# Two transformer blocks with sparse attention, convolution, cross-attention, feed-forward and routed experts

A Trainium2 kernel in raw Bass, and a series of changes to it. Each change is traced through the code, then its result is given.

Weights arrive as numbered units in a ring of four slots; Scalar rounds each unit into `w_hi`, Vector subtracts to get `w_lo`, and the Tensor engine multiplies the split halves in three matmuls and counts finished units in `unit_done`. In most of the kernel a PSUM bank is claimed by `take`, which waits until `bank_free` has reached the number of earlier claims, and whoever empties the bank raises that semaphore. The first attention runs over 16 heads: Tensor writes scores, Vector adds the bias and finds the maximum, Scalar exponentiates, the scaled probabilities are transposed, copied back to SBUF and multiplied with the values. The expert part runs 128 blocks in two parities: Scalar applies the activation, Vector multiplies by the routing weights, and the product is split into `h_hi` and `h_lo` for the down matmuls. All cross-engine order comes from explicit semaphore counts.

## The inputs

The reference program's inputs, by name, type and shape:

~~~text
x: float32 [1, 256, 1024]
mem: float32 [1, 256, 1024]
norm_mix_g: float32 [1, 1024]
w_in: float32 [1, 1024, 6704]
conv_dw_w: float32 [1, 31, 1024]
conv_dw_b: float32 [1, 1024]
conv_ln_g: float32 [1, 1024]
conv_ln_b: float32 [1, 1024]
conv_pw_w: float32 [1, 1024, 1024]
cmp_pos: float32 [1, 2, 32, 64]
cmp_w1: float32 [1, 2, 32, 64, 64]
cmp_w2: float32 [1, 2, 64, 64]
w_out: float32 [1, 1024, 1024]
norm_x_g: float32 [1, 1024]
xq_w: float32 [1, 1024, 1024]
xkv_w: float32 [1, 1024, 2048]
xo_w: float32 [1, 1024, 1024]
norm_ffn_g: float32 [1, 1024]
ffn_in_w: float32 [1, 1024, 5632]
ffn_out_w: float32 [1, 2816, 1024]
rel_bias: float32 [32, 16]
final_norm_g: float32 [1024]
norm1_g_2: float32 [1, 1024]
w_in_2: float32 [1, 1024, 2560]
ln_v_g_2: float32 [1, 512]
ln_v_b_2: float32 [1, 512]
w_spatial_2: float32 [1, 8, 128, 128]
b_spatial_2: float32 [1, 8, 128]
out_norm_a_g_2: float32 [1, 512]
out_norm_b_g_2: float32 [1, 512]
w_out_2: float32 [1, 1024, 1024]
norm2_g_2: float32 [1, 1024]
w_query_2: float32 [1, 1024, 2048]
sub_keys_2: float32 [1, 2, 128, 128]
expert_u_2: float32 [1, 16384, 1024]
expert_v_2: float32 [1, 16384, 1024]
final_norm_g_2: float32 [1024]
~~~

## The kernel

This version passes the check below. Parts that the changes do not touch are left out, as marked.

~~~python
from contextlib import ExitStack
import math
import numpy as np
import concourse.bass as bass
from concourse import mybir
F32 = mybir.dt.float32
F32R = mybir.dt.float32r
U32 = mybir.dt.uint32
ALU = mybir.AluOpType
ACT = mybir.ActivationFunctionType
AX = mybir.AxisListType.X
P = 128
S = 256
TT = S // P
D = 1024
KC = D // P
RING = 4
EPS = 1e-6
NEG = -1e30
MAX_FLOOR = -1e29
G, R, HD = 4, 4, 64
NH = G * R
CONV_W = 31
CMP_BLOCK, CMP_STRIDE = 32, 16
NCMP = (S - CMP_BLOCK) // CMP_STRIDE + 1
XH, XHD = 4, 256
FC = 22
H2, HD2 = 8, 64
PH, TOPK, NK = 8, 16, 128
NEXP = 128
STAGES = [("uconv", 16), ("q", 8), ("kc", 2), ("vc", 2), ("ks", 2), ("kw", 2), ("v", 4), ("gates", 1),
# ... lines 32 to 34 left out
FIRST, UNITS = {}, 0
# ... lines 36 to 39 left out
def build(nc, stream, xT_d, memT_d, cols_d, dw_d, onehot_d, relb_d, pos_d, w1_d, w2_d, ident_d, iota_d,
          lnv_d, rope_d, wsT_d, bs_d, lc_d, skT_d, fg_d, out_d):
    ctx = ExitStack()
    with ctx:
        def sb(name, shape, dt=F32):
            return ctx.enter_context(nc.sbuf_tensor(name, shape, dt))
        def sem(name):
            return ctx.enter_context(nc.semaphore(name))
# ... lines 48 to 66 left out
        def at(offset, *dims):
            n = int(np.prod(dims))
            v = arena[:, offset:offset + n]
            if len(dims) == 2:
                v = v.rearrange("p (a b) -> p a b", a=dims[0])
            elif len(dims) == 3:
                v = v.rearrange("p (a b c) -> p a b c", a=dims[0], b=dims[1])
            elif len(dims) == 4:
                v = v.rearrange("p (a b c d) -> p a b c d", a=dims[0], b=dims[1], c=dims[2])
            return v
# ... lines 77 to 81 left out
        kcT, vcT, ksT, kwT = (at(10240 + 512 * n, 2, S) for n in range(4))
        vrows = at(12288, TT, 512)
        gcon = at(13312, KC, S)
        gatt = at(15360, KC, S)
        bias = at(17408, NH, 384)
        w1 = [at(17408, CMP_BLOCK, P), at(23552, CMP_BLOCK, P)]
        z = [at(21504, CMP_BLOCK, 2, NCMP), at(22464, CMP_BLOCK, 2, NCMP)]
        kx = at(23552, KC, S)
        vx = at(25600, TT, D)
        vconv = at(27648, KC, CONV_W - 1 + S)
        prob = at(29936, 2, 800)
        dw = at(31536, KC, CONV_W)
        w2 = at(31784, 2, P)
        pos = at(32040, 2, CMP_BLOCK)
        cmid = at(32104, 2, 2 * NCMP)
        kcmp = at(32164, 2 * NCMP)
        gates = at(32194, 3, NH, TT)
        vcmp = at(32290, 2, P)
        mean = at(4096, S)
        onehot = at(6144, 512)
        relb = at(6656, NH)
        brow = at(6688, 512)
        pT = at(4096, 2, 2, 384)
        pcT = at(5632, 2, S)
        xprob = at(29936, 2, 512)
        xpT = at(4096, 2, 512)
        ua, va = at(6144, TT, 512), at(7168, TT, 512)
        q2, k2, v2 = (at(8192 + 1024 * n, TT, 512) for n in range(3))
        wsT = at(11264, 8, P)
        lnv = at(12288, 2, 512)
        rope = at(13312, TT, 2, 32)
        bs = at(13440, 8)
        stat = at(13448, 32)
        qk2T = at(13824, 2, 4, S)
        lc = at(15872, TT, S)
        mix = at(16384, 2, TT, 512)
        tmpA = at(18432, TT, 512)
        tmpB = at(19456, TT, 512)
# ... lines 120 to 122 left out
        qq = at(22528, 2 * PH, S)
        sc = at(26624, TT, 2 * PH, NK)
        rest = at(30720, 256)
        cand = at(6144, TT * PH, TOPK, TOPK)
# ... lines 127 to 143 left out
        bank = [ctx.enter_context(nc.psum_tensor(f"bank{b}", [P, 512], F32)) for b in range(8)]
        bias_d = nc.dram_tensor("bias_rows", [NH, P, 512], F32, kind="Internal")
# ... lines 146 to 217 left out
        U = FIRST
        (O_MIX, O_MEM, O_CONV, O_Y, O_X, O_XO, O_FFN, O_2, O_MIX2, O_PEER) = range(10)
        FIRST_USE = [U[n] for n in ("uconv", "xk", "pw", "wout", "xq", "xo", "ffn", "ua", "wout2", "wq2")]
        FROM_PSUM = (O_XO, O_MIX2)
        READY = [KC * (k + 1 - sum(f < k for f in FROM_PSUM)) for k in range(10)]
        uses, filled, base = [0] * 8, {}, {}
        def emptied(eng, name):
            b, n = filled[name]
            eng.wait_ge(bank_free[b], n)
# ... lines 227 to 229 left out
            def load(u, slot, guarded):
                if guarded:
                    sp.wait_ge(lo_ready, u - RING + 1)
                src = stream[u] if isinstance(u, int) else stream[bass.ds(u, 1)].rearrange("a p n -> p (a n)")
                sp.dma_start(raw[:, slot, :], src).then_inc(landed[slot], 16)
# ... lines 235 to 247 left out
        def _(pe):
            def take(b, name=None):
                if uses[b]:
                    pe.wait_ge(bank_free[b], uses[b])
                uses[b] += 1
                if name is not None:
                    filled[name] = (b, uses[b])
            def drained(*banks):
                for b in banks:
                    pe.wait_ge(bank_free[b], uses[b])
            def unit(u):
                pe.wait_ge(lo_ready, u + 1)
            def three(out, wh, wl, xh, xl, start, stop, **kw):
                pe.matmul(out, wh, xh, start=start, stop=False, **kw)
                pe.matmul(out, wh, xl, start=False, stop=False, **kw)
                return pe.matmul(out, wl, xh, start=False, stop=stop, **kw)
            def project_cols(u, b, name=None):
                s = u % RING
                unit(u)
                take(b, name)
                for c in range(KC):
                    c0 = slice(c * P, (c + 1) * P)
                    m = three(bank[b][:, 0:S], w_hi[:, s, c0], w_lo[:, s, c0], a_hi[:, c, :], a_lo[:, c, :],
                              c == 0, c == KC - 1)
                m.then_inc(unit_done, 1)
# ... lines 273 to 288 left out
            def operand(k):
                if k in FROM_PSUM:
                    drained(4, 5, 6, 7)
                else:
                    pe.wait_ge(opnd_ready, READY[k])
            def norm(k, ready=None):
                pe.wait_ge(norm_sq, k + 1)
                take(3, ("norm", k))
                for c in range(KC):
                    m = pe.matmul(bank[3][:, 0:S], ones[:], sq[:, c, :], start=c == 0, stop=c == KC - 1)
                m.then_inc(norm_sum, 1)
            pe.wait_ge(onehot_in, 32)
            take(2, "brow")
            pe.matmul(bank[2][0:NH, :], relb[0:32], onehot[0:32], start=True, stop=True).then_inc(brow_done, 1)
            pe.wait_ge(init, 2)
            norm(0)
# ... lines 305 to 328 left out
            for kv in range(2):
# ... lines 330 to 334 left out
                m.then_inc(cmp_h, 1)
            drained(0)
            take(2, "kcmp")
            pe.matmul(bank[2][:, 0:2 * NCMP], w2[:, 0, :], cmid[:, 0, :], start=True, stop=True).then_inc(cmp_o, 1)
            drained(1)
            take(3, "vcmp")
            for g2 in range(2):
                m = pe.matmul(bank[3][0:NCMP, g2 * P:(g2 + 1) * P], cmid[:, 1, g2 * NCMP:(g2 + 1) * NCMP], w2[:, 1, :],
                              start=True, stop=True)
            m.then_inc(cmp_o, 1)
            operand(O_MEM)
# ... lines 346 to 349 left out
            project_rows(U["xv"] + 4, 2, "xv1")
            drained(*range(8))
            def head(hh):
                c, s = hh // 2, hh % 2
                return c, slice(s * HD, (s + 1) * HD), 2 * (c // 4) + s, c // 4
            def nsa_scores(hh):
                c, r, g, gp = head(hh)
                for b, kT in enumerate((ksT, kwT)):
                    take(b, ("s", b, hh))
                    pe.matmul(bank[b][:, 0:P], qT[r, c, 0:P], kT[r, gp, 0:P], start=True, stop=True)
                    pe.matmul(bank[b][:, P:3 * P], qT[r, c, P:S], kT[r, gp, :], start=True, stop=True)
                b = 6 + hh % 2
                take(b, ("sc", hh))
                for t in range(TT):
                    m = pe.matmul(bank[b][:, 256 + t * NCMP:256 + (t + 1) * NCMP], qT[r, c, t * P:(t + 1) * P],
                                  kcmp[r, gp * NCMP:(gp + 1) * NCMP], start=True, stop=True)
                m.then_inc(scores, 1)
            def nsa_transposes(hh):
                s = hh % 2
                pe.wait_ge(scaled, hh + 1)
                for b in range(2):
                    take(2 + b, ("pT", b, hh))
                    for n, src in enumerate((0, 1, 2)):
                        pe.transpose(bank[2 + b][:, n * P:(n + 1) * P], prob[:, s, 384 * b + src * P:384 * b + (src + 1) * P], ident[:])
                for t in range(TT):
                    m = pe.transpose(bank[6 + s][0:NCMP, t * P:(t + 1) * P], prob[:, s, 768 + t * NCMP:768 + (t + 1) * NCMP], ident[:])
                m.then_inc(probsT, 1)
            def nsa_values(hh):
                c, r, g, gp = head(hh)
                s = hh % 2
                if s == 0:
                    take(4 + c % 2, ("o", c))
                o = bank[4 + c % 2]
                for name in (("pT", 0, hh), ("pT", 1, hh), ("sc", hh)):
                    emptied(pe, name)
                for b in range(2):
                    v0 = slice(b * 256 + g * HD, b * 256 + (g + 1) * HD)
                    pe.matmul(o[r, 0:S], vrows[:, 0, v0], pT[:, s, b, 0:S], start=b == 0, stop=False, skip_group_check=True)
                    pe.matmul(o[r, P:S], vrows[:, 1, v0], pT[:, s, b, S:S + P], start=False, stop=False, skip_group_check=True)
                pe.matmul(o[r, 0:S], vcmp[0:NCMP, gp, r], pcT[0:NCMP, s, :], start=False, stop=True,
                          skip_group_check=True).then_inc(attended, 1)
            nsa_scores(0)
            nsa_scores(1)
            nsa_transposes(0)
            for hh in range(NH):
                if hh + 2 < NH:
                    nsa_scores(hh + 2)
                if hh + 1 < NH:
                    nsa_transposes(hh + 1)
                nsa_values(hh)
            pe.wait_ge(taps, KC * CONV_W)
            take(0, "cmean")
            for c in range(KC):
                m = pe.matmul(bank[0][:, 0:S], ones[:], cacc[:, c, :], start=c == 0, stop=c == KC - 1)
            m.then_inc(conv_sum, 1)
            pe.wait_ge(conv_cent, 1)
            take(1, "cvar")
            for c in range(KC):
                m = pe.matmul(bank[1][:, 0:S], ones[:], hf[:, c, :], start=c == 0, stop=c == KC - 1)
            m.then_inc(conv_var, 1)
            for k, name in ((O_CONV, "pw"), (O_Y, "wout")):
                operand(k)
                for n in range(8):
                    project_cols(U[name] + n, 4 + cj % 4, (name, n))
# ... lines 414 to 419 left out
            def x_scores(h):
                take(h % 2, ("xs", h))
                for t in range(TT):
                    for k in range(2):
                        m = pe.matmul(bank[h % 2][:, t * S:(t + 1) * S], qT[:, 2 * h + k, t * P:(t + 1) * P],
                                      kx[:, 2 * h + k, :], start=k == 0, stop=k == 1)
                m.then_inc(xs, 1)
            drained(4, 5, 6, 7)
            x_scores(0)
            for h in range(XH):
# ... lines 430 to 432 left out
                pe.wait_ge(xs_scaled, h + 1)
                take(2 + s, ("xpt", h))
                for kt in range(2):
                    for t in range(TT):
# ... lines 437 to 460 left out
            def ffn_up(u, slot, b, free):
                pe.wait_ge(lo_ready, u + 1)
                if free is not None:
                    pe.wait_ge(bank_free[b], free)
                for c in range(KC):
                    c0 = slice(c * P, (c + 1) * P)
                    m = three(bank[b][:, 0:S], w_hi[:, slot, c0], w_lo[:, slot, c0], a_hi[:, c, :], a_lo[:, c, :],
                              c == 0, c == KC - 1)
                m.then_inc(unit_done, 1)
            def ffn_down(u, slot, f, par, last=False):
                pe.wait_ge(lo_ready, u + 1)
                pe.wait_ge(hid_ready, f + 1)
                for c in range(KC):
                    c0 = slice(c * P, (c + 1) * P)
                    m = three(bank[c // 2][:, (c % 2) * S:(c % 2 + 1) * S], w_hi[:, slot, c0], w_lo[:, slot, c0],
                              h_hi[:, par, :], h_lo[:, par, :], False, last, skip_group_check=True)
                m.then_inc(unit_done, 1)
# ... lines 478 to 520 left out
            def scores2(h):
                r, c, b = slice((h % 2) * HD2, (h % 2 + 1) * HD2), h // 2, h % 2
                take(b, ("s2", h))
                for t in range(TT):
                    m = pe.matmul(bank[b][:, t * S:(t + 1) * S], qk2T[r, 0, c, t * P:(t + 1) * P], qk2T[r, 1, c, :],
                                  start=True, stop=True)
                m.then_inc(s2, 1)
# ... lines 528 to 606 left out
            def expert_up(u, slot, b, free):
                pe.wait_ge(lo_ready, u + 1)
                pe.wait_ge(bank_free[b], free)
                for c in range(KC):
                    c0 = slice(c * P, (c + 1) * P)
                    m = three(bank[b][:, 0:S], w_hi[:, slot, c0], w_lo[:, slot, c0], a_hi[:, c, :], a_lo[:, c, :],
                              c == 0, c == KC - 1)
                m.then_inc(unit_done, 1)
            def expert_down(u, slot, n, par, last=False):
                pe.wait_ge(lo_ready, u + 1)
                pe.wait_ge(ehid_ready, n + 1)
# ... lines 618 to 642 left out
        def _(pool):
# ... lines 644 to 662 left out
            pool.wait_ge(brow_sb, 1)
            pool.dma_start(bias_d.ap(), brow[0:NH].unsqueeze(1).to_broadcast([NH, P, 512])).then_inc(brow_out, 16)
            pool.wait_ge(brow_out, 16)
            pool.wait_ge(opnd_ready, READY[O_MIX])
# ... lines 667 to 698 left out
        def _(act):
            rounded, seq = [0], [0]
            def hi(u, slot):
                act.wait_ge(landed[slot], (u - slot) * (16 // RING) + 16)
                if not isinstance(u, int) or u >= RING:
                    act.wait_ge(unit_done, u - RING + 1)
                act.activation(w_hi[:, slot, :], raw[:, slot, :], ACT.Copy).then_inc(hi_ready, 1)
            def hi_to(n):
                for u in range(rounded[0], min(n, UNITS)):
                    hi(u, u % RING)
                rounded[0] = max(rounded[0], n)
            def after(ins):
                ins.then_inc(act_seq, 1)
                seq[0] += 1
                act.wait_ge(act_seq, seq[0])
            def from_unit(u):
                hi_to(u + RING)
                act.wait_ge(unit_done, u + 1)
            def copy_cols(name, n, dst, scale=1.0, func=ACT.Copy):
                from_unit(U[name] + n)
                b, _ = filled[(name, n)]
                act.activation(dst, bank[b][:, 0:S], func, scale=scale).then_inc(bank_free[b], 1)
            def copy_rows(name, first, dst, scale=1.0, func=ACT.Copy):
                from_unit(first + 3)
                for t in range(TT):
                    b, _ = filled[(name, t)]
                    act.activation(dst[t], bank[b][:, :], func, scale=scale).then_inc(bank_free[b], 1)
            def norm(k):
                act.wait_ge(norm_sum, k + 1)
                if k:
                    act.wait_ge(norm_out, KC * k)
                act.activation(std[:], bank[3][:, 0:S], ACT.Sqrt, bias=eps[:, 0:1]).then_inc(bank_free[3], 1)
            def operand(k, source, ready, first=0, scale=None):
                hi_to(FIRST_USE[k] + RING - 1)
                act.wait_ge(unit_done, FIRST_USE[k]) if FIRST_USE[k] else None
                for c in range(KC):
                    ready(c)
                    act.activation(a_hi[:, c, :], source(c), ACT.Copy, scale=1.0 if scale is None else scale(c))\
                       .then_inc(opnd_hi, 1)
            def normed_operand(k, n):
                operand(k, lambda c: hf[:, c, :], lambda c: act.wait_ge(norm_out, KC * n + c + 1))
            def row_std(v, n):
                act.wait_ge(stat_ready, n)
                act.activation(v, v, ACT.Sqrt, bias=eps[:, 0:1]).then_inc(stat_std, 1)
            hi_to(RING)
            act.wait_ge(brow_done, 1)
            act.activation(brow[0:NH, 0:S], bank[2][0:NH, 0:S], ACT.Copy).then_inc(bank_free[2], 1)
            act.wait_ge(init, 2)
            norm(0)
# ... lines 748 to 757 left out
            for name, dst in (("kc", kcT), ("vc", vcT), ("ks", ksT), ("kw", kwT)):
                for j in range(2):
                    copy_cols(name, j, dst[:, j, :])
            copy_rows("v", U["v"], [vrows[:, t, :] for t in range(TT)])
            from_unit(U["gates"])
            for t in range(TT):
                b, _ = filled[("gates", t)]
                act.activation(gates[:, :, :, t], bank[b][:, 0:3 * NH].rearrange("p (b h) -> p b h", b=3), ACT.Sigmoid)\
                   .then_inc(bank_free[b], 1)
            for name, dst in (("gconv", gcon), ("gattn", gatt)):
                for j in range(8):
                    copy_cols(name, j, dst[:, j, :], func=ACT.Sigmoid)
# ... lines 770 to 772 left out
            act.wait_ge(cmp_o, 1)
            act.activation(kcmp, bank[2][:, 0:2 * NCMP], ACT.Copy).then_inc(bank_free[2], 1)
            act.wait_ge(cmp_o, 2)
            act.activation(vcmp[0:NCMP], bank[3][0:NCMP, 0:2 * P].rearrange("p (a b) -> p a b", a=2), ACT.Copy)\
               .then_inc(bank_free[3], 1)
            operand(O_MEM, lambda c: hf[:, c, :], lambda c: act.wait_ge(mem_in, 16))
            for j in range(8):
                copy_cols("xk", j, kx[:, j, :])
            for half in range(2):
                copy_rows(f"xv{half}", U["xv"] + 4 * half, [vx[:, t, half * 512:(half + 1) * 512] for t in range(TT)])
            def nsa_exp(hh):
                s = hh % 2
                act.wait_ge(biased, hh + 1)
                for b in range(3):
                    for t in range(TT):
                        n0, n1 = [(0, P), (P, 384)][t] if b < 2 else (t * NCMP, (t + 1) * NCMP)
                        v = prob[:, s, 384 * b + n0:384 * b + n1]
                        k = 2 * b + t
                        ins = act.activation(v, v, ACT.Exp, bias=mx[:, s, k:k + 1], accum_out=sums[:, s, k:k + 1])
                ins.then_inc(exped, 1)
            nsa_exp(0)
            nsa_exp(1)
            for hh in range(NH):
                act.wait_ge(probsT, hh + 1)
                if hh >= 2:
                    act.wait_ge(attended, hh - 1)
                act.activation(pT[:, hh % 2, 0, :], bank[2][:, 0:384], ACT.Copy).then_inc(bank_free[2], 1)
                if hh + 2 < NH:
                    nsa_exp(hh + 2)
            act.wait_ge(conv_var, 1)
            act.activation(std[:], bank[1][:, 0:S], ACT.Sqrt, bias=eps[:, 0:1]).then_inc(bank_free[1], 1)
            for c in range(KC):
                act.wait_ge(conv_ln, c + 1)
                act.activation(sq[:, c, :], hf[:, c, :], ACT.Silu, bias=cols[:, CONV_LNB, c:c + 1]).then_inc(conv_act, 1)
            operand(O_CONV, lambda c: sq[:, c, :], lambda c: act.wait_ge(conv_act, c + 1))
            hi_to(U["wout"] + RING - 1)
            operand(O_Y, lambda c: hf[:, c, :], lambda c: act.wait_ge(y_ready, c + 1))
            hi_to(U["xq"] + RING - 1)
            norm(1)
            normed_operand(O_X, 1)
            for j in range(8):
                copy_cols("xq", j, qT[:, j, :], scale=XHD ** -0.5)
            def x_exp(h):
                s = h % 2
                act.wait_ge(xs_max, h + 1)
                if h >= 2:
                    act.wait_ge(xpt, h - 1)
                for t in range(TT):
                    ins = act.activation(xprob[:, s, t * S:(t + 1) * S], bank[s][:, t * S:(t + 1) * S], ACT.Exp,
                                         bias=mx[:, s, t:t + 1], accum_out=sums[:, s, t:t + 1])
                ins.then_inc(bank_free[s], 1)
            hi_to(U["xo"] + RING - 1)
            x_exp(0)
            for h in range(XH):
# ... lines 827 to 830 left out
                if h >= 2:
                    act.wait_ge(xo_done, 2 * (h - 1))
                act.activation(xpT[:, s, :], bank[2 + s][:, :], ACT.Copy).then_inc(bank_free[2 + s], 1)
                for k in range(2):
                    c = 2 * h + k
                    act.wait_ge(xo_done, c + 1)
                    b, _ = filled[("xo_in", c)]
                    act.activation(a_hi[:, c, :], bank[b][:, 0:S], ACT.Copy).then_inc(opnd_hi, 1)
            hi_to(U["ffn"] + RING - 1)
            norm(2)
            normed_operand(O_FFN, 2)
            u0 = U["ffn"]
            def ffn_act(u, k, par, f, n):
                b = 4 + 2 * par
                act.wait_ge(unit_done, u + 1)
                if f is not None:
                    act.wait_ge(hid_ready, f)
                act.activation(act2[:, par, :], bank[b][:, 0:S], ACT.Silu).then_inc(bank_free[b], 1)
            def ffn_hi(par, n, k):
                act.wait_ge(bank_free[5 + 2 * par], n)
                act.activation(h_hi[:, par, :], act2[:, par, :], ACT.Copy).then_inc(hid_hi, 1)
            n0 = base["ffn"]
            hi(u0 + RING - 1, (u0 + RING - 1) % RING)
# ... lines 854 to 881 left out
            for n in range(2):
                for half in range(2):
                    act.wait_ge(qk_t, 2 * n + half + 1)
                    act.activation(qk2T[:, n, 2 * half:2 * half + 2, :].rearrange("p a b -> p (a b)"), bank[6 + half][:, :],
                                   ACT.Copy).then_inc(bank_free[6 + half], 1)
            def exp2(h):
                s = h % 2
                act.wait_ge(s2_biased, h + 1)
                for t in range(TT):
                    v = prob2[:, s, t * S:(t + 1) * S]
                    ins = act.activation(v, v, ACT.Exp, bias=mx[:, s, t:t + 1], accum_out=sums[:, s, t:t + 1])
                ins.then_inc(s2_exp, 1)
            exp2(0)
            for h in range(H2):
# ... lines 896 to 899 left out
                if h >= 2:
                    act.wait_ge(o2, h - 1)
                act.activation(pT2[:, s, :], bank[2 + s][:, :], ACT.Copy).then_inc(bank_free[2 + s], 1)
            row_std(stat[:, 4:8], TT + 1)
            for c in range(KC):
                act.wait_ge(mix_t, c + 1)
                b, _ = filled[("mixT", c)]
                act.activation(a_hi[:, c, :], bank[b][:, 0:S], ACT.Copy, scale=cols[:, G_OUT2, c:c + 1]).then_inc(opnd_hi, 1)
            hi_to(U["wq2"] + RING - 1)
            norm(5)
# ... lines 910 to 912 left out
            for t in range(TT):
                for n in range(4):
                    act.wait_ge(sk_s, 4 * t + n + 1)
                    b, _ = filled[("sk", t, n)]
                    act.activation(sc[:, t, 4 * n:4 * n + 4, :].rearrange("p a b -> p (a b)"), bank[b][:, :], ACT.Copy)\
                       .then_inc(bank_free[b], 1)
            act.wait_ge(c_sub, 1)
            act.activation(pick[:, 2, :, :], pick[:, 2, :, :], ACT.Exp).then_inc(c_exp, 1)
            for t in range(TT):
                act.wait_ge(route_t, t + 1)
                act.activation(routeT[:, :, t * P:(t + 1) * P], bank[4 + t][:, 0:384].rearrange("p (a b) -> p a b", a=3), ACT.Copy)\
                   .then_inc(bank_free[4 + t], 1)
            with act.Fori(0, S // 8) as i:
                for q in range(2):
                    act.wait_ge(wall_ps, i * 4 + (2 + 2 * q + 2))
                    act.activation(wall[:, :, bass.ds(i * 8 + 4 * q, 4)].rearrange("p i t -> p t i"),
                                   bank[4 + q][:, :].rearrange("p (t i) -> p t i", t=4), ACT.Copy).then_inc(bank_free[4 + q], 1)
            u0 = U["experts"]
            n0 = base["experts"]
            def expert_gelu(u, par, n):
                act.wait_ge(unit_done, u + 1)
                if n is not None:
                    act.wait_ge(ehid_ready, n)
                act.activation(act2[:, par, :], bank[4 + par][:, 0:S], ACT.Gelu_apprx_tanh).then_inc(bank_free[4 + par], 1)
            def expert_hi(par, n):
                act.wait_ge(prod_e, n + 1)
                act.activation(h_hi[:, par, :], act2[:, par, :], ACT.Copy).then_inc(ehid_hi, 1)
            hi_to(u0 + RING - 1)
            expert_gelu(u0, 0, None)
            hi(u0 + 3, (u0 + 3) % RING)
            expert_hi(0, 0)
            with act.Fori(0, NEXP // 2 - 1) as i:
                for k in range(2):
                    u, par = u0 + 1 + 2 * k, (k + 1) % 2
                    hi(i * 4 + (u + 3), (u + 3) % RING)
                    expert_gelu(i * 4 + u, par, i * 2 + (k + 1))
                    hi(i * 4 + (u + 4), (u + 4) % RING)
                    expert_hi(par, i * 2 + (1 + k))
            n = NEXP - 1
            u = u0 + 1 + 2 * (n - 1)
            expert_gelu(u, 1, n)
            expert_hi(1, n)
            row_std(sums[:, 0, 0:TT], TT + 2)
        @block.vector
        def _(dve):
            split_done, seq = [0], [0]
            def lo(u, slot):
                dve.wait_ge(hi_ready, u + 1)
                dve.tensor_tensor(w_lo[:, slot, :], raw[:, slot, :], w_hi[:, slot, :].bitcast(F32), ALU.subtract)\
                   .then_inc(lo_ready, 1)
            def lo_to(n):
                for u in range(split_done[0], min(n, UNITS)):
                    lo(u, u % RING)
                split_done[0] = max(split_done[0], n)
            def after(ins):
                ins.then_inc(dve_seq, 1)
                seq[0] += 1
                dve.wait_ge(dve_seq, seq[0])
            def from_unit(u):
                lo_to(u + RING)
                dve.wait_ge(unit_done, u + 1)
            def squares(k, n):
                dve.tensor_tensor(sq, xT, xT, ALU.mult).then_inc(norm_sq, 1)
            def rstd(b_name):
                emptied(dve, b_name)
                after(dve.reciprocal(std[:], std[:]))
            def normed(n, gain, dst):
                rstd(("norm", n))
                for c in range(KC):
                    dve.scalar_tensor_tensor(dst[:, c, :], xT[:, c, :], cols[:, gain, c:c + 1], std[:], ALU.mult, ALU.mult)\
                       .then_inc(norm_out, 1)
            def operand_rest(k, source):
                lo_to(FIRST_USE[k] + RING - 1)
                h0 = KC * k
                for c in range(KC):
                    dve.wait_ge(opnd_hi, h0 + c + 1)
                    dve.tensor_tensor(a_lo[:, c, :], source(c), a_hi[:, c, :].bitcast(F32), ALU.subtract)\
                       .then_inc(opnd_ready, 1)
            def residual(name):
                for j in range(KC):
                    from_unit(U[name] + j)
                    b, _ = filled[(name, j)]
                    dve.tensor_tensor(xT[:, j, :], bank[b][:, 0:S], xT[:, j, :], ALU.add).then_inc(bank_free[b], 1)
                for j in range(KC):
                    emptied(dve, (name, j))
# ... lines 998 to 1000 left out
            dve.wait_ge(onehot_in, 32)
            dve.memset(brow[0:NH, S:2 * S], NEG).then_inc(brow_sb, 1)
            dve.wait_ge(consts_in, 48)
            normed(0, G_MIX, hf)
# ... lines 1005 to 1015 left out
            def tap(n):
                k, c = n // KC, n % KC
                v, w = vconv[:, c, k:k + S], dw[:, c, k:k + 1]
                if k == 0:
                    ins = dve.tensor_scalar(cacc[:, c, :], v, w, cols[:, CONV_B, c:c + 1], ALU.mult, ALU.add)
                else:
                    dve.wait_ge(taps, n - KC + 1)
                    ins = dve.scalar_tensor_tensor(cacc[:, c, :], v, w, cacc[:, c, :], ALU.mult, ALU.add)
                ins.then_inc(taps, 1)
            first, last = U["q"], U["pw"]
            for u in range(first, last):
                if u == U["v"]:
                    for kv, (name, off) in enumerate((("kc", 10240), ("vc", 10752))):
                        for j in range(2):
                            emptied(dve, (name, j))
                        if kv == 0:
                            dve.wait_ge(w1_in, 16 * 12)
# ... lines 1033 to 1040 left out
            for t in range(TT):
                emptied(dve, ("gates", t))
            emptied(dve, ("gattn", 7))
            dve.wait_ge(bias_in, 16 * NH)
            def nsa_bias(hh):
                s = hh % 2
                dve.wait_ge(scores, hh + 1)
                if hh >= 2:
                    dve.wait_ge(probsT, hh - 1)
                for b in range(2):
                    for t in range(TT):
                        n0, n1 = ((0, P), (P, 384))[t]
                        ins = dve.tensor_tensor_reduce(prob[:, s, 384 * b + n0:384 * b + n1], bank[b][:, n0:n1],
                                                       bias[:, hh, P:S] if t == 0 else bias[:, hh, 0:S], 1.0, MAX_FLOOR,
                                                       ALU.add, ALU.max, mx[:, s, 2 * b + t:2 * b + t + 1])
                    ins.then_inc(bank_free[b], 1)
                for t in range(TT):
                    j0 = CMP_BLOCK - 1 + P * (1 - t)
                    ins = dve.tensor_tensor_reduce(prob[:, s, 768 + t * NCMP:768 + (t + 1) * NCMP],
                                                   bank[6 + s][:, S + t * NCMP:S + (t + 1) * NCMP],
                                                   bias[:, hh, j0:j0 + CMP_STRIDE * (NCMP - 1) + 1:CMP_STRIDE], 1.0, MAX_FLOOR,
                                                   ALU.add, ALU.max, mx[:, s, 4 + t:5 + t])
                after(ins)
                for b in range(2):
                    emptied(dve, ("s", b, hh))
                dve.tensor_scalar(mx[:, s, :], mx[:, s, :], -1.0, None, ALU.mult).then_inc(biased, 1)
            def nsa_scale(hh):
                s = hh % 2
                dve.wait_ge(exped, hh + 1)
                after(dve.tensor_scalar(rinv[:, s, :], sums[:, s, :], 1e-30, None, ALU.max))
                after(dve.reciprocal(rinv[:, s, :], rinv[:, s, :]))
                r3 = rinv[:, s, :].rearrange("p (b t) -> p b t", b=3)
                dve.tensor_tensor(r3, r3, gates[:, :, hh, :], ALU.mult).then_inc(scale_ready, 1)
            def nsa_gated(c):
                dve.wait_ge(attended, 2 * c + 2)
                b, _ = filled[("o", c)]
                dve.tensor_tensor(gatt[:, c, :], bank[b][:, 0:S], gatt[:, c, :], ALU.mult).then_inc(bank_free[b], 1)
            nsa_bias(0)
            nsa_scale(0)
            nsa_bias(1)
            for hh in range(NH):
                s = hh % 2
                if hh + 1 < NH:
                    nsa_scale(hh + 1)
                dve.wait_ge(probsT, hh + 1)
                if hh >= 2:
                    dve.wait_ge(attended, hh - 1)
                dve.tensor_copy(pcT[0:NCMP, s, :], bank[6 + s][0:NCMP, 0:S]).then_inc(bank_free[6 + s], 1)
                dve.tensor_copy(pT[:, s, 1, :], bank[3][:, 0:384]).then_inc(bank_free[3], 1)
                if hh + 2 < NH:
                    nsa_bias(hh + 2)
                if s == 0 and hh:
                    nsa_gated(hh // 2 - 1)
            nsa_gated(KC - 1)
            dve.wait_ge(conv_sum, 1)
            dve.wait_ge(taps, KC * CONV_W)
            dve.tensor_tensor(cacc, cacc, bank[0][:, 0:S].unsqueeze(1).to_broadcast([P, KC, S]), ALU.subtract)\
               .then_inc(bank_free[0], 1)
            emptied(dve, "cmean")
            dve.tensor_tensor(hf, cacc, cacc, ALU.mult).then_inc(conv_cent, 1)
            dve.wait_ge(conv_var, 1)
            rstd("cvar")
            for c in range(KC):
                dve.scalar_tensor_tensor(hf[:, c, :], cacc[:, c, :], cols[:, CONV_LNG, c:c + 1], std[:], ALU.mult, ALU.mult)\
                   .then_inc(conv_ln, 1)
            operand_rest(O_CONV, lambda c: sq[:, c, :])
            for j in range(KC):
                from_unit(U["pw"] + j) if j < KC - 1 else (lo_to(U["wout"] + RING - 1), dve.wait_ge(unit_done, U["wout"]))
                b, _ = filled[("pw", j)]
                dve.tensor_tensor(cacc[:, j, :], bank[b][:, 0:S], gcon[:, j, :], ALU.mult).then_inc(bank_free[b], 1)
                emptied(dve, ("pw", j))
                if j == 0:
                    dve.wait_ge(conv_act, KC)
                    emptied(dve, ("o", KC - 1))
                    emptied(dve, ("o", KC - 2))
                dve.tensor_tensor(hf[:, j, :], cacc[:, j, :], gatt[:, j, :], ALU.add).then_inc(y_ready, 1)
            operand_rest(O_Y, lambda c: hf[:, c, :])
            residual("wout")
# ... lines 1119 to 1121 left out
            def x_max(h):
                s = h % 2
                dve.wait_ge(xs, h + 1)
                after(dve.tensor_reduce(mx[:, s, 0:TT], bank[s][:, :].rearrange("p (a b) -> p a b", a=TT), AX, ALU.max))
                dve.tensor_scalar(mx[:, s, 0:TT], mx[:, s, 0:TT], -1.0, None, ALU.mult).then_inc(xs_max, 1)
            lo_to(U["xo"] + RING - 1)
            x_max(0)
# ... lines 1129 to 1147 left out
            def ffn_product(u, par, n):
                dve.wait_ge(unit_done, u + 2)
                dve.wait_ge(bank_free[4 + 2 * par], n)
                dve.tensor_tensor(act2[:, par, :], bank[5 + 2 * par][:, 0:S], act2[:, par, :], ALU.mult)\
                   .then_inc(bank_free[5 + 2 * par], 1)
            def hidden_rest(par, hi_sem, ready, n):
                dve.wait_ge(hi_sem, n)
                dve.tensor_tensor(h_lo[:, par, :], act2[:, par, :], h_hi[:, par, :].bitcast(F32), ALU.subtract)\
                   .then_inc(ready, 1)
# ... lines 1157 to 1235 left out
            def bias2(h):
# ... lines 1237 to 1244 left out
                emptied(dve, ("s2", h))
                dve.tensor_scalar(mx[:, s, 0:TT], mx[:, s, 0:TT], -1.0, None, ALU.mult).then_inc(s2_biased, 1)
            bias2(0)
            for h in range(H2):
# ... lines 1249 to 1286 left out
            def top16(x, values, places, spare):
                after(dve.max(values[:, 0:8], x))
                dve.max_index(places[:, 0:8], values[:, 0:8], x)
                after(dve.match_replace(spare, values[:, 0:8], x, -3.4e38))
                after(dve.max(values[:, 8:16], spare))
                after(dve.max_index(places[:, 8:16], values[:, 8:16], spare))
# ... lines 1293 to 1329 left out
                        def r(n):
                            return routeT[:, n, bass.ds(i * 8 + (2 * pair + k), 1)]
# ... lines 1332 to 1335 left out
            def expert_product(par, tile, n, done):
                dve.wait_ge(bank_free[4 + par], n)
                w = wall[:, bass.ds(tile, 1), :].rearrange("p a t -> p (a t)")
                dve.tensor_tensor(act2[:, par, :], act2[:, par, :], w, ALU.mult).then_inc(prod_e, 1)
# ... lines 1340 to 1369 left out
def c_units(w):
    k, n = w.shape
    return w.reshape(KC, P, n // P, P).transpose(2, 1, 0, 3).reshape(n // P, P, D)
def r_units(w):
    return w.reshape(4, 2, P, 512).transpose(0, 2, 1, 3).reshape(4, P, D)
def chunks(v):
    return np.ascontiguousarray(v.reshape(KC, P, -1).transpose(1, 0, 2))
def distance_buckets():
    n = np.arange(S)
    nf = np.maximum(n, 1).astype(np.float32)
    large = 16 + (np.log(nf / np.float32(16)) / np.float32(math.log(8)) * np.float32(16)).astype(np.int32)
    return np.where(n < 16, n, np.minimum(large, 31))
def kernel(**inputs):
    import concourse.bacc as bacc
    from concourse.bass_utils import run_bass_kernel_spmd
    a = {k: np.asarray(v) for k, v in inputs.items()}
    heads = [(2 * gp + g) * R + r for gp in range(2) for r in range(R) for g in range(2)]
    feats = np.concatenate([np.arange(h * HD, (h + 1) * HD) for h in heads])
    w = a["w_in"][0]
    cut = np.cumsum([2 * D, NH * HD] + [G * HD] * 6 + [3 * NH, D, D])
    wu, wq, wkc, wvc, wks, wvs, wkw, wvw, wg, wgc, wga = np.split(w, cut[:-1], axis=1)
    glu = np.stack([wu[:, :D].reshape(D, KC, P), wu[:, D:].reshape(D, KC, P)], axis=2).reshape(D, 2 * D)
    wg = wg.reshape(D, 3, NH)[:, [1, 2, 0]][:, :, heads].reshape(D, 3 * NH)
    gates = np.concatenate([wg, np.zeros((D, P - 3 * NH), np.float32)], axis=1)
    xkv, fin, fout = a["xkv_w"][0], a["ffn_in_w"][0], a["ffn_out_w"][0]
    F = FC * P
    fa, fb, fd = c_units(fin[:, :F]), c_units(fin[:, F:]), fout.reshape(FC, P, D)
    ffn = [fa[0], fb[0]]
    for f in range(1, FC):
        ffn += [fa[f], fb[f], fd[f - 1]]
    ffn.append(fd[FC - 1])
    w2i = a["w_in_2"][0]
    eu = a["expert_u_2"][0].reshape(NEXP, P, KC, P).transpose(0, 3, 2, 1).reshape(NEXP, P, D)
    ev = a["expert_v_2"][0].reshape(NEXP, P, D)
    experts = [eu[0]]
    for n in range(1, NEXP):
        experts += [eu[n], ev[n - 1]]
    experts.append(ev[NEXP - 1])
# ... lines 1408 to 1420 left out
    onehot[distance_buckets()[S - 1 - m], m] = 1.0
    q, k = np.arange(S)[:, None], np.arange(S)[None, :]
    seen = (np.abs(q - k) <= 64).astype(int) + ((q - k) % 4 == 0) + ((q - k) % 16 == 0)
    lc = np.where(seen > 0, np.log(np.maximum(seen, 1)), NEG).astype(np.float32).reshape(TT, P, S).transpose(1, 0, 2)
    inv = (1.0 / (np.float32(10000.0) ** (np.arange(0, HD2, 2, dtype=np.float32) / np.float32(HD2)))).astype(np.float32)
    ang = np.arange(S, dtype=np.float32)[:, None] * inv[None, :]
    rope = np.stack([np.cos(ang), np.sin(ang)], axis=1).astype(np.float32).reshape(TT, P, 2, 32).transpose(1, 0, 2, 3)
    host = {
        "stream": stream, "xT": chunks(a["x"][0].T), "memT": chunks(a["mem"][0].T), "cols": cols,
        "dw": chunks(a["conv_dw_w"][0].T), "onehot": onehot, "relb": a["rel_bias"][:, heads],
        "pos": a["cmp_pos"][0].transpose(0, 2, 1), "w1": a["cmp_w1"][0].transpose(0, 2, 1, 3), "w2": a["cmp_w2"][0],
        "ident": np.eye(P, dtype=np.float32), "iota": np.tile(np.arange(P, dtype=np.float32), (P, 1)),
# ... lines 1433 to 1438 left out
    for name, v in host.items():
        arrays[f"in_{name}"] = np.ascontiguousarray(v)
        args.append(nc.dram_tensor(f"in_{name}", v.shape, F32, kind="ExternalInput").ap())
    out = nc.dram_tensor("out_rows", (S, D), F32, kind="ExternalOutput").ap()
# ... lines 1443 to 1446 left out
~~~

## The check

Each version is built for the chip and then run in the instruction-level simulator with its race detector on. The run must end, and the outputs must be finite and agree with the reference within bounds. A version can fail by a data race (a PSUM bank conflict among them), a semaphore race, a deadlock, NaN or inf, wrong values, a read of memory that it has not written, or a refusal by the build. The simulator fills memory that was never written with NaN and refuses most reads of bytes that still belong to an earlier tile.

## Change 1, to the kernel above

~~~diff
--- before.py
+++ after.py
@@ -389,13 +389,10 @@
                 pe.matmul(o[r, 0:S], vcmp[0:NCMP, gp, r], pcT[0:NCMP, s, :], start=False, stop=True,
                           skip_group_check=True).then_inc(attended, 1)
             nsa_scores(0)
-            nsa_scores(1)
-            nsa_transposes(0)
             for hh in range(NH):
-                if hh + 2 < NH:
-                    nsa_scores(hh + 2)
                 if hh + 1 < NH:
-                    nsa_transposes(hh + 1)
+                    nsa_scores(hh + 1)
+                nsa_transposes(hh)
                 nsa_values(hh)
             pe.wait_ge(taps, KC * CONV_W)
             take(0, "cmean")
~~~

The PE attention loop now issues `nsa_scores` one head ahead instead of two and runs `nsa_transposes(hh)` directly before `nsa_values(hh)`, leaving the other engines' loops unchanged. Two things are to be checked: whether every wait in `nsa_bias(hh + 2)`, `nsa_exp(hh + 2)` and `nsa_scale(hh + 1)` can be met in the new PE order, and whether each `take` of banks 0 to 3 and 6 to 7 still follows that bank's last read.

PE issues `nsa_scores(hh + 1)`, then `nsa_transposes(hh)`, then `nsa_values(hh)`, and the last awaits head hh's copies. On Scalar that copy stands behind `nsa_exp(hh + 1)`, on Vector behind `nsa_scale(hh + 1)`; both rest on `nsa_bias(hh + 1)` and so on scores PE has already issued. `nsa_bias(hh + 2)` awaits `probsT` at hh + 1 and `scores` at hh + 3. It and `nsa_exp(hh + 2)` follow the copies in their loops, so `nsa_values(hh)` completes without them, and PE supplies `nsa_scores(hh + 2)` next. The copies' `attended` count of hh - 1 asks only for heads through hh - 2. Every wait can be met.

`take` waits for as many `bank_free` increments as there were earlier takes. Banks 0 and 1 get one take per head and one increment in `nsa_bias`; banks 2 and 3 one take and one copy. Banks 6 and 7 are taken in `nsa_scores` and freed by the `pcT` copy, which follows the bias read on Vector. So `nsa_scores(hh + 1)` waits for head hh - 1's copy, whose `probsT` count hh came one PE iteration earlier. Each take follows the last read.

Verdict: it passes the check.

Result: the version passed the check.

## Change 2, on top of change 1

~~~diff
--- before.py
+++ after.py
@@ -101,7 +101,7 @@
         onehot = at(6144, 512)
         relb = at(6656, NH)
         brow = at(6688, 512)
-        pT = at(4096, 2, 2, 384)
+        pT = at(4096, 2, 768)
         pcT = at(5632, 2, S)
         xprob = at(29936, 2, 512)
         xpT = at(4096, 2, 512)
@@ -368,7 +368,7 @@
                 s = hh % 2
                 pe.wait_ge(scaled, hh + 1)
                 for b in range(2):
-                    take(2 + b, ("pT", b, hh))
+                    take(2 + b)
                     for n, src in enumerate((0, 1, 2)):
                         pe.transpose(bank[2 + b][:, n * P:(n + 1) * P], prob[:, s, 384 * b + src * P:384 * b + (src + 1) * P], ident[:])
                 for t in range(TT):
@@ -380,12 +380,11 @@
                 if s == 0:
                     take(4 + c % 2, ("o", c))
                 o = bank[4 + c % 2]
-                for name in (("pT", 0, hh), ("pT", 1, hh), ("sc", hh)):
-                    emptied(pe, name)
+                drained(2, 3, 6 + s)
                 for b in range(2):
                     v0 = slice(b * 256 + g * HD, b * 256 + (g + 1) * HD)
-                    pe.matmul(o[r, 0:S], vrows[:, 0, v0], pT[:, s, b, 0:S], start=b == 0, stop=False, skip_group_check=True)
-                    pe.matmul(o[r, P:S], vrows[:, 1, v0], pT[:, s, b, S:S + P], start=False, stop=False, skip_group_check=True)
+                    pe.matmul(o[r, 0:S], vrows[:, 0, v0], pT[:, b, 0:S], start=b == 0, stop=False, skip_group_check=True)
+                    pe.matmul(o[r, P:S], vrows[:, 1, v0], pT[:, b, S:S + P], start=False, stop=False, skip_group_check=True)
                 pe.matmul(o[r, 0:S], vcmp[0:NCMP, gp, r], pcT[0:NCMP, s, :], start=False, stop=True,
                           skip_group_check=True).then_inc(attended, 1)
             nsa_scores(0)
@@ -788,14 +787,13 @@
                         ins = act.activation(v, v, ACT.Exp, bias=mx[:, s, k:k + 1], accum_out=sums[:, s, k:k + 1])
                 ins.then_inc(exped, 1)
             nsa_exp(0)
-            nsa_exp(1)
             for hh in range(NH):
+                if hh + 1 < NH:
+                    nsa_exp(hh + 1)
                 act.wait_ge(probsT, hh + 1)
-                if hh >= 2:
-                    act.wait_ge(attended, hh - 1)
-                act.activation(pT[:, hh % 2, 0, :], bank[2][:, 0:384], ACT.Copy).then_inc(bank_free[2], 1)
-                if hh + 2 < NH:
-                    nsa_exp(hh + 2)
+                if hh:
+                    act.wait_ge(attended, hh)
+                act.activation(pT[:, 0, 0:384], bank[2][:, 0:384], ACT.Copy).then_inc(bank_free[2], 1)
             act.wait_ge(conv_var, 1)
             act.activation(std[:], bank[1][:, 0:S], ACT.Sqrt, bias=eps[:, 0:1]).then_inc(bank_free[1], 1)
             for c in range(KC):
@@ -1061,34 +1059,25 @@
                 for b in range(2):
                     emptied(dve, ("s", b, hh))
                 dve.tensor_scalar(mx[:, s, :], mx[:, s, :], -1.0, None, ALU.mult).then_inc(biased, 1)
-            def nsa_scale(hh):
-                s = hh % 2
+            nsa_bias(0)
+            for hh in range(NH):
+                s, c = hh % 2, hh // 2
+                if hh + 1 < NH:
+                    nsa_bias(hh + 1)
                 dve.wait_ge(exped, hh + 1)
                 after(dve.tensor_scalar(rinv[:, s, :], sums[:, s, :], 1e-30, None, ALU.max))
                 after(dve.reciprocal(rinv[:, s, :], rinv[:, s, :]))
                 r3 = rinv[:, s, :].rearrange("p (b t) -> p b t", b=3)
                 dve.tensor_tensor(r3, r3, gates[:, :, hh, :], ALU.mult).then_inc(scale_ready, 1)
-            def nsa_gated(c):
-                dve.wait_ge(attended, 2 * c + 2)
-                b, _ = filled[("o", c)]
-                dve.tensor_tensor(gatt[:, c, :], bank[b][:, 0:S], gatt[:, c, :], ALU.mult).then_inc(bank_free[b], 1)
-            nsa_bias(0)
-            nsa_scale(0)
-            nsa_bias(1)
-            for hh in range(NH):
-                s = hh % 2
-                if hh + 1 < NH:
-                    nsa_scale(hh + 1)
                 dve.wait_ge(probsT, hh + 1)
-                if hh >= 2:
-                    dve.wait_ge(attended, hh - 1)
+                if hh:
+                    dve.wait_ge(attended, hh)
+                dve.tensor_copy(pT[:, 1, 0:384], bank[3][:, 0:384]).then_inc(bank_free[3], 1)
                 dve.tensor_copy(pcT[0:NCMP, s, :], bank[6 + s][0:NCMP, 0:S]).then_inc(bank_free[6 + s], 1)
-                dve.tensor_copy(pT[:, s, 1, :], bank[3][:, 0:384]).then_inc(bank_free[3], 1)
-                if hh + 2 < NH:
-                    nsa_bias(hh + 2)
-                if s == 0 and hh:
-                    nsa_gated(hh // 2 - 1)
-            nsa_gated(KC - 1)
+                if s:
+                    dve.wait_ge(attended, hh + 1)
+                    b, _ = filled[("o", c)]
+                    dve.tensor_tensor(gatt[:, c, :], bank[b][:, 0:S], gatt[:, c, :], ALU.mult).then_inc(bank_free[b], 1)
             dve.wait_ge(conv_sum, 1)
             dve.wait_ge(taps, KC * CONV_W)
             dve.tensor_tensor(cacc, cacc, bank[0][:, 0:S].unsqueeze(1).to_broadcast([P, KC, S]), ALU.subtract)\
~~~

The change keeps one copy of `pT` instead of two, replaces the named `emptied` waits in `nsa_values` by `drained`, and reorders the Scalar and Vector attention loops to work one head ahead. Two things are to be checked: whether `pT` is rewritten only after `nsa_values` of the previous head has read it, and whether `drained(2, 3, 6 + s)` waits for exactly head `hh`'s copies, without a circular wait.

Scalar writes `pT[:, 0, 0:384]` and Vector `pT[:, 1, 0:384]`, each behind a wait for `attended` at hh when hh is not 0. `attended` rises once per head, on the last matmul of `nsa_values`. The Trainium skill, page "TensorE: Matmul & The Clock Gate", states that matmuls start and complete in program order, so a count of hh means heads 0 to hh - 1 have read `pT`. Its 2 × 768 columns from 4096 end at 5632, where `pcT` begins.

At `nsa_values(hh)` PE has issued scores through head hh + 1 and transposes through hh. The last take of banks 2 and 3 is therefore head hh's; scores for hh + 1 took the other of banks 6 and 7, so `drained(2, 3, 6 + s)` names exactly the three copies of head hh.

Those copies need `probsT` at hh + 1 and `attended` at hh, both from earlier PE work. Ahead of them stand `nsa_exp(hh + 1)` and `nsa_bias(hh + 1)`, fed by scores issued before the transposes. The odd-head product awaits `attended` at hh + 1 only after Vector's own copies. No circle closes.

Verdict: it passes the check.

Result: the version passed the check.

## Change 3, on top of change 2

~~~diff
--- before.py
+++ after.py
@@ -945,7 +945,7 @@
                     expert_hi(par, i * 2 + (1 + k))
             n = NEXP - 1
             u = u0 + 1 + 2 * (n - 1)
-            expert_gelu(u, 1, n)
+            expert_gelu(u, 1, n - 1)
             expert_hi(1, n)
             row_std(sums[:, 0, 0:TT], TT + 2)
         @block.vector
@@ -1375,7 +1375,7 @@
     cut = np.cumsum([2 * D, NH * HD] + [G * HD] * 6 + [3 * NH, D, D])
     wu, wq, wkc, wvc, wks, wvs, wkw, wvw, wg, wgc, wga = np.split(w, cut[:-1], axis=1)
     glu = np.stack([wu[:, :D].reshape(D, KC, P), wu[:, D:].reshape(D, KC, P)], axis=2).reshape(D, 2 * D)
-    wg = wg.reshape(D, 3, NH)[:, [1, 2, 0]][:, :, heads].reshape(D, 3 * NH)
+    wg = wg.reshape(D, 3, NH)[:, :, heads].reshape(D, 3 * NH)
     gates = np.concatenate([wg, np.zeros((D, P - 3 * NH), np.float32)], axis=1)
     xkv, fin, fout = a["xkv_w"][0], a["ffn_in_w"][0], a["ffn_out_w"][0]
     F = FC * P
~~~

The change lowers the last `expert_gelu` call's `ehid_ready` count from `n` to `n - 1` and packs the three blocks of `wg` in their original order. Two things are to be checked: whether `ehid_ready` at `n - 1` proves that the last reader of `act2[:, 1, :]` has finished, and whether each block of `gates` multiplies the branch of `prob` that it belongs to.

In the last `expert_gelu` call n is 127 and the parity is 1, so `act2[:, 1, :]` was last used by expert 125. `expert_down` awaits `ehid_ready` at n + 1 for expert n, so expert 125's `hidden_rest` is increment 126. The new count n - 1 is 126, which proves that read done; this edit harms nothing.

`nsa_scores` fills bank 0 from `ksT`, bank 1 from `kwT` and the third score block from `kcmp`. `nsa_exp` stores their sums at `k = 2 * b + t`, so in `r3` block 0 is selected, block 1 window, block 2 compressed, and `dve.tensor_tensor(r3, r3, gates[:, :, hh, :], ALU.mult)` pairs `gates` by the same b. The version it starts from packs source blocks 1, 2, 0 into gate blocks 0, 1, 2, so the source order is compressed, selected, window, like the split into `wkc`, `wks`, `wkw`.

With `[:, [1, 2, 0]]` gone, the selected branch is scaled by the compressed gate, window by the selected gate and compressed by the window gate, for every head and token. The sigmoids stay finite and this edit changes no wait, so the kernel ends with wrong attention sums.

Verdict: it gives wrong values.

Result: the version gave wrong values.

~~~text
output 0 (1, 256, 1024): relative error 1.103e+00 (under 2e-2 is asked for); farthest at (0, 158, 1): -26.38768196105957 for 16.95499038696289
~~~

## Change 4, on top of change 2

~~~diff
--- before.py
+++ after.py
@@ -933,14 +933,14 @@
                 act.wait_ge(prod_e, n + 1)
                 act.activation(h_hi[:, par, :], act2[:, par, :], ACT.Copy).then_inc(ehid_hi, 1)
             hi_to(u0 + RING - 1)
-            expert_gelu(u0, 0, None)
+            expert_gelu(u0, 0, 0)
             hi(u0 + 3, (u0 + 3) % RING)
             expert_hi(0, 0)
             with act.Fori(0, NEXP // 2 - 1) as i:
                 for k in range(2):
                     u, par = u0 + 1 + 2 * k, (k + 1) % 2
                     hi(i * 4 + (u + 3), (u + 3) % RING)
-                    expert_gelu(i * 4 + u, par, i * 2 + (k + 1))
+                    expert_gelu(i * 4 + u, par, i * 2 + k)
                     hi(i * 4 + (u + 4), (u + 4) % RING)
                     expert_hi(par, i * 2 + (1 + k))
             n = NEXP - 1
~~~

The change lowers by one the `ehid_ready` count that `expert_gelu` awaits inside the expert loop, and gives the first call a count of 0 in place of `None`. Two things are to be checked: whether the lower count still proves that `act2[:, par, :]` has been read by its previous expert's `hidden_rest`, and whether `expert_hi` still overwrites `h_hi[:, par, :]` only after that expert's `expert_down` and `hidden_rest` have read it.

Inside the loop the call serves expert e = i * 2 + k + 1 with parity e % 2, so the slice of `act2` was last used by expert e - 2. `expert_down` awaits `ehid_ready` at n + 1 for expert n, which makes expert e - 2's `hidden_rest` increment e - 1. The new count `i * 2 + k` is e - 1, exactly that increment. For e = 1 it is 0, and parity 1 has no earlier expert; the first call's 0 is met at once, like `None`.

`expert_hi` writes `h_hi[:, par, :]` after `expert_gelu` of the same expert on the same Scalar queue, so it stands behind the same count: `hidden_rest` of e - 2 has read the slice. The other reader is the down product. `experts += [eu[n], ev[n - 1]]` puts `eu[e]` at unit 2e - 1 of the section and `ev[e - 2]` at 2e - 2, directly before it. `expert_gelu` awaits `unit_done` at u + 1, a count that includes unit 2e - 2, so that product is finished too. Both readers precede the overwrite.

Verdict: it passes the check.

Result: the version passed the check.
